# Ordering of the Vector engine's multiply-and-reduce taps in the decode-sample depthwise convolution

A Trainium2 kernel in raw Bass, reviewed for correctness before it was run.

## The reference

~~~python
import math
import jax, jax.numpy as jnp
from jax import lax
import numpy as np
D_MODEL = 1024
BATCH = 1
SEQ = 512
DEPTH = 1
DEC_BATCH = 8
DEC_SEQ = 4
PAST_LEN = 1024
PAGE_SIZE = 128
D_CONV = D_MODEL // 2
CONV_W = 31
N_HEADS = 16
HEAD_DIM = D_MODEL // N_HEADS
N_KV_HEADS = 4
KV_GROUP = N_HEADS // N_KV_HEADS
IDX_HEADS = 8
IDX_DIM = 64
TOPK_MAX = 256
Q_BLOCK = 128
ROPE_THETA = 500000.0
ROPE_FRAC = 4
PEER_HEADS = 8
PEER_NKEYS = 128
PEER_N_EXPERTS = PEER_NKEYS * PEER_NKEYS
PEER_DQ = 128
PEER_TOPK = 16
PEER_BLOCK = 128
ALPHA = (2.0 * DEPTH) ** 0.25
BETA = (8.0 * DEPTH) ** -0.25
LN_EPS = 1e-5
kernel_name = 'gated_conformer_dsa_peer_decoder_step'
def _proj_layout():
    sizes = (2 * D_CONV, N_HEADS * HEAD_DIM, N_KV_HEADS * HEAD_DIM, N_KV_HEADS * HEAD_DIM,
             IDX_HEADS * IDX_DIM, IDX_DIM, IDX_HEADS, D_MODEL, D_MODEL)
    pts, acc = [], 0
    for s in sizes[:-1]:
        acc += s
        pts.append(acc)
    return sizes, pts
def layer_norm(x, g, b):
    xf = x.astype(jnp.float32)
    mu = jnp.mean(xf, axis=-1, keepdims=True)
    var = jnp.mean(jnp.square(xf - mu), axis=-1, keepdims=True)
    return ((xf - mu) * lax.rsqrt(var + LN_EPS) * g + b).astype(x.dtype)
def partial_rope(x, pos):
    d = x.shape[-1]
    r = d // ROPE_FRAC
    half = r // 2
    inv = jnp.power(ROPE_THETA, -jnp.arange(half, dtype=jnp.float32) / half)
    ang = pos.astype(jnp.float32)[:, None] * inv
    cos = jnp.cos(ang)[:, None, :]
    sin = jnp.sin(ang)[:, None, :]
    x1 = x[..., :half].astype(jnp.float32)
    x2 = x[..., half:r].astype(jnp.float32)
    rot = jnp.concatenate([x1 * cos - x2 * sin, x2 * cos + x1 * sin], axis=-1)
    return jnp.concatenate([rot.astype(x.dtype), x[..., r:]], axis=-1)
def glu(z):
    a, b = jnp.split(z, 2, axis=-1)
    return a * jax.nn.sigmoid(b)
def project_inputs(x, pos, w_in):
    N, T, _ = x.shape
    _, pts = _proj_layout()
    z = jnp.einsum('ntd,dc->ntc', x, w_in)
    glu_in, q, k, v, qi, ki, wi, g_conv, g_attn = jnp.split(z, pts, axis=-1)
    u = glu(glu_in)
    q = partial_rope(q.reshape(N, T, N_HEADS, HEAD_DIM), pos)
    k = partial_rope(k.reshape(N, T, N_KV_HEADS, HEAD_DIM), pos)
    v = v.reshape(N, T, N_KV_HEADS, HEAD_DIM)
    qi = partial_rope(qi.reshape(N, T, IDX_HEADS, IDX_DIM), pos)
    ki = partial_rope(ki[:, :, None, :], pos)[:, :, 0, :]
    return u, q, k, v, qi, ki, wi, g_conv, g_attn
def conformer_conv(u, prev, conv_w, conv_b, conv_ln_g, conv_ln_b, w_conv_out):
    full = jnp.concatenate([prev, u], axis=1)
    y = lax.conv_general_dilated(full, conv_w[:, None, :], window_strides=(1,), padding='VALID',
                                 dimension_numbers=('NWC', 'WIO', 'NWC'),
                                 feature_group_count=D_CONV) + conv_b
    y = jax.nn.silu(layer_norm(y, conv_ln_g, conv_ln_b))
    out = jnp.einsum('ntc,cd->ntd', y, w_conv_out)
    return out, full[:, -(CONV_W - 1):]
def indexer_scores(qi, wi, ki):
    s = jax.nn.relu(jnp.einsum('nqhd,nld->nqhl', qi, ki).astype(jnp.float32))
    w = wi.astype(jnp.float32) * (IDX_HEADS * IDX_DIM) ** -0.5
    return jnp.einsum('nqh,nqhl->nql', w, s)
def select_keys(score, qpos, topk):
    kpos = jnp.arange(score.shape[-1], dtype=jnp.int32)
    adm = kpos[None, None, :] <= qpos[None, :, None]
    top_s, idx = lax.top_k(jnp.where(adm, score, -jnp.inf), topk)
    return idx, jnp.isfinite(top_s)
def sparse_attend(q, ks, vs, valid):
    N, tq = q.shape[:2]
    qg = q.reshape(N, tq, N_KV_HEADS, KV_GROUP, HEAD_DIM)
    s = jnp.einsum('nqhgd,nqkhd->nqhgk', qg, ks).astype(jnp.float32) * HEAD_DIM ** -0.5
    s = jnp.where(valid[:, :, None, None, :], s, -jnp.inf)
    p = jax.nn.softmax(s, axis=-1)
    o = jnp.einsum('nqhgk,nqkhd->nqhgd', p.astype(vs.dtype), vs)
    return o.reshape(N, tq, N_HEADS * HEAD_DIM)
_gather_rows = jax.vmap(lambda a, i: jnp.take(a, i, axis=0))
def attn_prompt(q, k, v, qi, ki, wi):
    N, T = q.shape[:2]
    topk = min(TOPK_MAX, T // 4)
    nb = T // Q_BLOCK
    pos = jnp.arange(T, dtype=jnp.int32)
    def blocks(a):
        return a.reshape((N, nb, Q_BLOCK) + a.shape[2:]).swapaxes(0, 1)
    def body(xs):
        qb, qib, wib, pb = xs
        idx, valid = select_keys(indexer_scores(qib, wib, ki), pb, topk)
        return sparse_attend(qb, _gather_rows(k, idx), _gather_rows(v, idx), valid)
    o = lax.map(body, (blocks(q), blocks(qi), blocks(wi), pos.reshape(nb, Q_BLOCK)))
    return o.swapaxes(0, 1).reshape(N, T, N_HEADS * HEAD_DIM)
def attn_sample(q, k_new, v_new, qi, ki_new, wi, cache_k, cache_v, cache_kidx, page_table):
    N, tq = q.shape[:2]
    past = page_table.shape[1] * PAGE_SIZE
    L = past + tq
    topk = min(TOPK_MAX, L // 4)
    ki_past = cache_kidx[page_table].reshape(N, past, IDX_DIM)
    ki_all = jnp.concatenate([ki_past, ki_new.astype(ki_past.dtype)], axis=1)
    qpos = past + jnp.arange(tq, dtype=jnp.int32)
    idx, valid = select_keys(indexer_scores(qi, wi, ki_all), qpos, topk)
    in_past = (idx < past)[..., None, None]
    pidx = jnp.minimum(idx, past - 1)
    n_idx = jnp.arange(N, dtype=jnp.int32)[:, None, None]
    phys = page_table[n_idx, pidx // PAGE_SIZE]
    slot = pidx % PAGE_SIZE
    nidx = jnp.clip(idx - past, 0, tq - 1)
    ks = jnp.where(in_past, cache_k[phys, slot], _gather_rows(k_new, nidx))
    vs = jnp.where(in_past, cache_v[phys, slot], _gather_rows(v_new, nidx))
    return sparse_attend(q, ks, vs, valid)
def peer_ffn(x2, peer_w_query, peer_keys1, peer_keys2, peer_u, peer_v):
    n = x2.shape[0]
    qh = jnp.einsum('nd,dhk->nhk', x2, peer_w_query)
    q1, q2 = qh[..., :PEER_DQ // 2], qh[..., PEER_DQ // 2:]
    s1 = jnp.einsum('nhk,hmk->nhm', q1, peer_keys1).astype(jnp.float32)
    s2 = jnp.einsum('nhk,hmk->nhm', q2, peer_keys2).astype(jnp.float32)
    t1, i1 = lax.top_k(s1, PEER_TOPK)
    t2, i2 = lax.top_k(s2, PEER_TOPK)
    cand = (t1[..., :, None] + t2[..., None, :]).reshape(n, PEER_HEADS, PEER_TOPK * PEER_TOPK)
    cidx = (i1[..., :, None] * PEER_NKEYS + i2[..., None, :]).reshape(n, PEER_HEADS, PEER_TOPK * PEER_TOPK)
    ts, j = lax.top_k(cand, PEER_TOPK)
    eidx = jnp.take_along_axis(cidx, j, axis=-1)
    g = jax.nn.softmax(ts, axis=-1)
    u = peer_u[eidx]
    v = peer_v[eidx]
    a = jax.nn.gelu(jnp.einsum('nd,nhed->nhe', x2, u).astype(jnp.float32), approximate=False)
    return jnp.einsum('nhe,nhed->nd', (g * a).astype(v.dtype), v)
def merge_and_channel_mix(x, conv_out, attn_out, g_conv, g_attn, w_out, ln1_g, ln1_b,
                          peer_w_query, peer_keys1, peer_keys2, peer_u, peer_v, ln2_g, ln2_b, blocked):
    m = jax.nn.sigmoid(g_conv) * conv_out + jax.nn.sigmoid(g_attn) * attn_out
    h = layer_norm(ALPHA * x + jnp.einsum('ntd,de->nte', m, w_out), ln1_g, ln1_b)
    N, T, D = h.shape
    h2 = h.reshape(N * T, D)
    fn = lambda hb: peer_ffn(hb, peer_w_query, peer_keys1, peer_keys2, peer_u, peer_v)
    if blocked:
        f = lax.map(fn, h2.reshape(-1, PEER_BLOCK, D)).reshape(N * T, D)
    else:
        f = fn(h2)
    return layer_norm(ALPHA * h + f.reshape(N, T, D), ln2_g, ln2_b)
def setup_inputs(seed: int = 0) -> dict:
    key = jax.random.key(seed)
    ks = jax.random.split(key, 24)
    n_pages = PAST_LEN // PAGE_SIZE
    n_used = DEC_BATCH * n_pages
    n_pool = n_used + max(1, n_used // 4)
    nrm = lambda k, shape: jax.random.normal(k, shape, dtype=jnp.float32)
    sizes, _ = _proj_layout()
    col_scale = jnp.concatenate([jnp.full((s,), sc, dtype=jnp.float32) for s, sc in
                                 zip(sizes, (1.0, 1.0, 1.0, BETA, 1.0, 1.0, 1.0, 1.0, 1.0))])
    page_table = jax.random.permutation(ks[0], n_pool)[:n_used].reshape(DEC_BATCH, n_pages).astype(jnp.int32)
    return {
        'x_prompt': nrm(ks[1], (BATCH, SEQ, D_MODEL)),
        'x_sample': nrm(ks[2], (DEC_BATCH, DEC_SEQ, D_MODEL)),
        'cache_k': nrm(ks[3], (n_pool, PAGE_SIZE, N_KV_HEADS, HEAD_DIM)),
        'cache_v': nrm(ks[4], (n_pool, PAGE_SIZE, N_KV_HEADS, HEAD_DIM)) * BETA,
        'cache_kidx': nrm(ks[5], (n_pool, PAGE_SIZE, IDX_DIM)),
        'state_conv': nrm(ks[6], (DEC_BATCH, CONV_W - 1, D_CONV)) * 0.5,
        'page_table': page_table,
        'w_in': nrm(ks[7], (D_MODEL, sum(sizes))) * D_MODEL ** -0.5 * col_scale,
        'conv_w': nrm(ks[8], (CONV_W, D_CONV)) * CONV_W ** -0.5,
        'conv_b': nrm(ks[9], (D_CONV,)) * 0.01,
        'conv_ln_g': 1.0 + 0.05 * nrm(ks[10], (D_CONV,)),
        'conv_ln_b': 0.01 * nrm(ks[11], (D_CONV,)),
        'w_conv_out': nrm(ks[12], (D_CONV, D_MODEL)) * D_CONV ** -0.5 * BETA,
        'w_out': nrm(ks[13], (D_MODEL, D_MODEL)) * D_MODEL ** -0.5 * BETA,
        'ln1_g': 1.0 + 0.05 * nrm(ks[14], (D_MODEL,)),
        'ln1_b': 0.01 * nrm(ks[15], (D_MODEL,)),
        'peer_w_query': nrm(ks[16], (D_MODEL, PEER_HEADS, PEER_DQ)) * D_MODEL ** -0.5,
        'peer_keys1': nrm(ks[17], (PEER_HEADS, PEER_NKEYS, PEER_DQ // 2)) * (PEER_DQ // 2) ** -0.5,
        'peer_keys2': nrm(ks[18], (PEER_HEADS, PEER_NKEYS, PEER_DQ // 2)) * (PEER_DQ // 2) ** -0.5,
        'peer_u': nrm(ks[19], (PEER_N_EXPERTS, D_MODEL)) * D_MODEL ** -0.5,
        'peer_v': nrm(ks[20], (PEER_N_EXPERTS, D_MODEL)) * BETA,
        'ln2_g': 1.0 + 0.05 * nrm(ks[21], (D_MODEL,)),
        'ln2_b': 0.01 * nrm(ks[22], (D_MODEL,)),
    }
def reference(x_prompt, x_sample, cache_k, cache_v, cache_kidx, state_conv, page_table,
              w_in, conv_w, conv_b, conv_ln_g, conv_ln_b, w_conv_out, w_out, ln1_g, ln1_b,
              peer_w_query, peer_keys1, peer_keys2, peer_u, peer_v, ln2_g, ln2_b):
    yp, ys = x_prompt, x_sample
    for _ in range(DEPTH):
        T = yp.shape[1]
        pos_p = jnp.arange(T, dtype=jnp.int32)
        u, q, k_p, v_p, qi, kidx_p, wi, gc, ga = project_inputs(yp, pos_p, w_in)
        prev0 = jnp.zeros((yp.shape[0], CONV_W - 1, D_CONV), u.dtype)
        conv_o, conv_p = conformer_conv(u, prev0, conv_w, conv_b, conv_ln_g, conv_ln_b, w_conv_out)
        attn_o = attn_prompt(q, k_p, v_p, qi, kidx_p, wi)
        yp = merge_and_channel_mix(yp, conv_o, attn_o, gc, ga, w_out, ln1_g, ln1_b, peer_w_query,
                                   peer_keys1, peer_keys2, peer_u, peer_v, ln2_g, ln2_b, True)
        past = page_table.shape[1] * PAGE_SIZE
        pos_s = past + jnp.arange(ys.shape[1], dtype=jnp.int32)
        u, q, k_s, v_s, qi, kidx_s, wi, gc, ga = project_inputs(ys, pos_s, w_in)
        conv_o, conv_s = conformer_conv(u, state_conv.astype(u.dtype), conv_w, conv_b, conv_ln_g,
                                        conv_ln_b, w_conv_out)
        attn_o = attn_sample(q, k_s, v_s, qi, kidx_s, wi, cache_k, cache_v, cache_kidx, page_table)
        ys = merge_and_channel_mix(ys, conv_o, attn_o, gc, ga, w_out, ln1_g, ln1_b, peer_w_query,
                                   peer_keys1, peer_keys2, peer_u, peer_v, ln2_g, ln2_b, False)
    return (yp, ys, k_p, v_p, kidx_p, conv_p, k_s, v_s, kidx_s, conv_s)
_drawn_inputs = setup_inputs
def setup_inputs(seed=0):
    import zlib
    import numpy as np
    out = dict(_drawn_inputs(seed))
    spreads = {}
    factors = {'conv_b': 4.539, 'conv_ln_b': 6.29, 'ln2_b': 5.67}
    for name, (base, spread) in spreads.items():
        noise = np.random.default_rng([zlib.crc32(name.encode()), seed]).standard_normal(out[name].shape)
        drawn = base * np.exp(spread * noise) if base else spread * noise
        out[name] = __import__('jax').numpy.asarray(drawn.astype(out[name].dtype))
    for name, factor in factors.items():
        out[name] = (out[name] * factor).astype(out[name].dtype)
    return out
~~~

## The kernel before

This version failed with a data race:

~~~text
RaceCondition: Single-core race (core 0)
WRITE(soft_score) without proper synchronization with prior op READ(soft_score) which is DVE instruction #2307, but this WRITE is only synchronized with DVE instructions through #2306.
Prior Instruction I-16403 : DVE TensorReduce wait:S[dve_chain4]>=2 out=[dt.float32@conv_acc_set:[[512, 128], [4, 16]]] in=[dt.float32@soft_score_set+2560:[[3072, 128], [31, 16], [1, 31]]] op=AluOpType.add axis=AxisListType.X  update:S[dve_chain4]++1
Current Instruction I-16404 : DVE TensorTensor out=[dt.float32@soft_score_set+2560:[[3072, 128], [1, 496]]] in=[dt.float32@queries_set+1:[[1536, 128], [34, 16], [1, 31]], dt.float32@conv_p_set:[[136, 128], [34, 2], [0, 8], [1, 31]]] op=AluOpType.mult  update:S[dve_chain4]++1
~~~

Parts that the change does not touch are left out, as marked.

~~~python
from contextlib import ExitStack
import itertools
import numpy as np
import concourse.bass as bass
from concourse import mybir
F32 = mybir.dt.float32
U32 = mybir.dt.uint32
I32 = mybir.dt.int32
ALU = mybir.AluOpType
ACT = mybir.ActivationFunctionType
AX = mybir.AxisListType
P = 128
D_MODEL = 1024
SEQ = 512
N_TILES = SEQ // P
DEC_BATCH, DEC_SEQ = 8, 4
N_SAMPLE = DEC_BATCH * DEC_SEQ
N_TOKENS = SEQ + N_SAMPLE
PAST_LEN, PAGE = 1024, 128
N_PAGES = PAST_LEN // PAGE
N_POOL = 80
D_CONV, CONV_W = 512, 31
N_HEADS, HEAD_DIM, N_KV = 16, 64, 4
KV_GROUP = N_HEADS // N_KV
D_KV = N_KV * HEAD_DIM
IDX_HEADS, IDX_DIM = 8, 64
ROPE_THETA, ROPE_DIM = 500000.0, 16
TOPK_PROMPT = min(256, SEQ // 4)
L_SAMPLE = PAST_LEN + DEC_SEQ
TOPK_SAMPLE = min(256, L_SAMPLE // 4)
PEER_HEADS, PEER_NKEYS, PEER_DQ, PEER_TOPK = 8, 128, 128, 16
SLOTS = PEER_HEADS * PEER_TOPK
ALPHA = 2.0 ** 0.25
LN_EPS = 1e-5
ATT_SCALE = HEAD_DIM ** -0.5
IDX_SCALE = (IDX_HEADS * IDX_DIM) ** -0.5
KC = D_MODEL // P
CC = D_CONV // P
MASKED = -1.0e30
TAKEN = -3.0e38
TAKEN_LIMIT = -2.0e38
Z_A, Z_B = 0, D_CONV
Z_Q = Z_B + D_CONV
Z_K = Z_Q + N_HEADS * HEAD_DIM
Z_QI = Z_K + D_KV
Z_KI = Z_QI + IDX_HEADS * IDX_DIM
Z_V = Z_KI + IDX_DIM
Z_WI = Z_V + D_KV
Z_GC = Z_WI + IDX_HEADS
Z_GA = Z_GC + D_MODEL
Z_COLS = Z_GA + D_MODEL
N_ROT = (Z_V - Z_Q) // HEAD_DIM
HEAD_AT = [(2 * (i // 8) + i % 2) * KV_GROUP + i // 2 % KV_GROUP for i in range(N_HEADS)]
BLK = 512
N_BLK = Z_COLS // BLK
BLK_REST = Z_COLS - N_BLK * BLK
PLACES, W_PLACES, END_PLACES = 11, 6, 8
QUAD, N_QUADS, LONE = 32, 4, 2
CONV_PARAMS = CONV_W + 3
QB = 2 * DEC_SEQ
HALF = P // 2
DEC_PAIRS = DEC_BATCH // 2
S_HEADS = PEER_HEADS // 4
# ... lines 64 to 66 left out
def _build(nc, io, ctx):
    class Chain:
        def __init__(self, eng, semaphore):
            self.eng, self.sem, self.n = eng, semaphore, 0
        def mark(self, ins):
            ins.then_inc(self.sem, 1)
            self.n += 1
            return self.n
        def until(self, n):
            self.eng.wait_ge(self.sem, n)
        def link(self, ins):
            self.until(self.mark(ins))
    def sb(name, cols, parts=P, dt=F32):
        return ctx.enter_context(nc.sbuf_tensor(name, [parts, cols], dt))
# ... lines 81 to 91 left out
    N_PAIRS, IDX_PAIRS, KV_PAIRS = N_HEADS // 2, IDX_HEADS // 2, N_KV // 2
# ... lines 93 to 106 left out
    U_COLS = CC * (P + CONV_W - 1)
# ... lines 108 to 121 left out
    bank = [ctx.enter_context(nc.psum_tensor(f"bank{i}", [P, BLK], F32)) for i in range(4)]
    acc = ctx.enter_context(nc.psum_tensor("acc", [P, D_MODEL], F32))
    wide = ctx.enter_context(nc.psum_tensor("wide", [P, D_MODEL], F32))
    s_bank = bank[0:2]
    t_bank = bank[2:4]
    zs = nc.dram_tensor("z_rows", (N_TILES + 1, P, Z_COLS), F32, kind="Internal").ap()
    att_s = nc.dram_tensor("att_sample", (DEC_BATCH, HALF, HEAD_DIM), F32, kind="Internal").ap()
    h_s = nc.dram_tensor("h_sample", (N_SAMPLE, D_MODEL), F32, kind="Internal").ap()
    N_HALVES = 2 * N_BLK + 1
# ... lines 131 to 135 left out
    W_SLOTS = 4
# ... lines 137 to 140 left out
    COLS_W = 2 * QUAD - 1
# ... lines 142 to 199 left out
    def sem(name):
        return ctx.enter_context(nc.semaphore(name))
# ... lines 202 to 313 left out
    K_COLS = L_SAMPLE
    KV_COLS = PAST_LEN * D_KV // P
# ... lines 316 to 327 left out
    smp_sel = conv_acc[:, P + 64:2 * P].rearrange("p (r n) -> p r n", r=2)
    smp_taps = soft_score[:, 2560:2560 + 2 * DEC_BATCH * CONV_W].rearrange("p (c b k) -> p c b k", c=2, b=DEC_BATCH)
    smp_qbd = soft_score[:, 2184:2440].rearrange("p (r j n) -> p r j n", r=2, j=2)
    def query_block(rows, r, half):
# ... lines 332 to 343 left out
    smp_stat = small[:, 176:190]
    smp_acc3 = conv_acc[:, 0:CC * N_SAMPLE].rearrange("p (c b n) -> p c b n", c=CC, b=DEC_BATCH)
    smp_acc = conv_acc[:, 0:CC * N_SAMPLE].rearrange("p (c n) -> p c n", c=CC)
    page_s = small[0:1, 192:192 + DEC_BATCH * N_PAGES].bitcast(I32)
    S_T = N_TILES
    block = ctx.enter_context(nc.Block())
    GROUPS = 6
    LAST = N_TILES - 1
    Q_SLOTS = SLOTS // 4
    MIXED_FROM, SLOT_US, LANDING, LANDING_MIXED = 580.0, 1.4, 9.0, 13.0
    EARLY_V, SLOW_U = (5 * P // 8, P // 4, P // 4, P // 4), 24
# ... lines 355 to 380 left out
    FETCHES = list(fetches())
# ... lines 382 to 395 left out
    CLOCK_T = ((0.0, 0.0), (0.012, 10.0), (0.02, 12.0), (0.05, 22.0), (0.09, 36.0), (0.2, 75.0), (0.48, 160.0),
# ... lines 397 to 399 left out
    CLOCK_S = ((0.0, 0.0), (0.04, 32.0), (0.21, 72.0), (0.48, 190.0), (0.84, 300.0), (1.18, 370.0), (1.3, 385.0))
# ... lines 401 to 412 left out
    UNIT = 11.5
    N_TARGETS = N_TILES
# ... lines 415 to 420 left out
    SKIPPED = {4: (0, Z_QI - 4 * BLK), 5: (Z_KI - 5 * BLK, BLK)}
# ... lines 422 to 435 left out
    Z_EARLY = 7 * BLK
# ... lines 437 to 440 left out
    AT_IDX, AT_TOPK, AT_ATT, AT_TAIL, AT_PEER = 0.05, 0.09, 0.20, 0.48, 0.71
    AT_S_SUM, AT_S_TOPK, AT_S_ATT, AT_S_TAIL, AT_S_END = 0.04, 0.21, 0.48, 0.84, 1.18
    S_ROUNDS, S_PER_ROUND = 2, 4
    S_IDX_STEP = (AT_S_TOPK - AT_S_SUM) / S_ROUNDS
    S_ATT_STEP = (AT_S_TAIL - AT_S_ATT) / (DEC_PAIRS + 0.2)
# ... lines 446 to 467 left out
    HOMES = dict(homes())
# ... lines 469 to 1459 left out
    def _(dve):
        chains = [Chain(dve, x) for x in dve_chain]
        ln2 = Chain(dve, ln2_chain)
        V = nc.vector
# ... lines 1464 to 1473 left out
        def turn(chain, n, first, heads):
# ... lines 1475 to 1483 left out
            chain.link(V.tensor_tensor(with_sin[:, :, half:], x[:, :, 0:half], sin[1], ALU.mult))
            return V.tensor_tensor(x, with_cos, with_sin, ALU.add)
        def take_top(chain, values, rounds, lo, hi):
            top = top8[0:values.shape[0], :]
# ... lines 1488 to 1493 left out
        def norm(chain, dst, src, n, width, number, second=False):
            st, mv, rs = (f_stats, f_mean_var, f_rstd) if second else (stats, mean_var, rstd)
            k = width // BLK
            for i in range(k):
                m = chain.mark(V.bn_stats(st[0:n, 6 * i:6 * i + 6], src[0:n, i * BLK:(i + 1) * BLK]))
            chain.until(m)
            chain.link(V.bn_aggr(mv[0:n, :], st[0:n, 0:6 * k]))
            V.tensor_scalar(mv[0:n, 1:2], mv[0:n, 1:2], LN_EPS, None,
                            ALU.add).then_inc(var2_ready if second else var_ready, 1)
            dve.wait_ge(std2_ready if second else std_ready, number + 1)
            chain.link(V.reciprocal(rs[0:n, :], rs[0:n, :]))
# ... lines 1505 to 1508 left out
            dve.wait_ge(conv_t, t + 1)
            norm(chain, conv_n, t_bank[0], n, D_CONV, 2 * t).then_inc(conv_normed, 1)
            yield conv_at(0.54, n)
            if t:
                dve.wait_ge(gates_ready, t)
            else:
                dve.wait_ge(z_taken, N_BLK + 1)
            dve.wait_ge(conv_mm, t + 1)
            gc = zt[0:n, Z_GC:Z_GC + D_MODEL]
            chain.link(V.tensor_tensor(gc, gc, wide[0:n, :], ALU.mult))
        def tail(t, tokens_here):
            chain, n = chains[t], tokens_here
            att, gc, ga = (zt[0:n, z:z + D_MODEL] for z in (Z_Q, Z_GC, Z_GA))
            yield tail_at(0.541, tokens_here)
            chain.link(V.tensor_tensor(ga, ga, att, ALU.mult))
            V.tensor_tensor(gc, gc, ga, ALU.add).then_inc(merged, 1)
            yield tail_at(0.62, tokens_here)
            dve.wait_ge(out_mm, t + 1)
            dve.wait_ge(x_in, 32 * t + 32)
            h_t = h_of[t % 2]
            h = h_t[0:n, :]
            chain.link(V.scalar_tensor_tensor(h, h, ALPHA, wide[0:n, :], ALU.mult, ALU.add))
            chain.link(norm(chain, h_t, h_t, n, D_MODEL, 2 * t + 1))
            yield tail_at(0.63, tokens_here)
            chain.link(V.tensor_tensor(h, h, ln_gb[0:n, 0, :], ALU.mult))
            V.tensor_tensor(h, h, ln_gb[0:n, 1, :], ALU.add).then_inc(h_ready, 1)
            yield tail_at(AT_PEER, tokens_here)
            dve.wait_ge(key_copied, 4 * t + (2 if t == S_T else 4))
            e, gate = e_of[place_of(t)], g_of[place_of(t)]
            heads, keys, n = (S_HEADS, sk_s, P) if t == S_T else (PEER_HEADS, sk, n)
            for hd in range(heads):
                lo, span = PEER_TOPK * hd, 0.034 * PEER_HEADS / heads
                at = AT_PEER + span * hd
                for side in range(2):
                    yield tail_at(at + 0.2 * span * side, tokens_here)
                    s, tv, ti = keys[0:n, hd, side, :], top_v[0:n, hd, side, :], top_i[0:n, hd, side, :]
                    chain.link(V.max(tv[:, 0:8], s))
                    chain.mark(V.max_index(ti[:, 0:8], tv[:, 0:8], s))
                    chain.link(V.match_replace(s, tv[:, 0:8], s, TAKEN))
                    chain.link(V.max(tv[:, 8:16], s))
                    m = chain.mark(V.max_index(ti[:, 8:16], tv[:, 8:16], s))
                chain.until(m)
                yield tail_at(at + 0.4 * span, tokens_here)
                chain.mark(V.tensor_copy(top_if[0:n, hd], top_i[0:n, hd]))
                chain.link(V.tensor_tensor(
                    cand[0:n, hd].rearrange("p (i j) -> p i j", i=PEER_TOPK),
                    top_v[0:n, hd, 0, :].unsqueeze(2).to_broadcast([n, PEER_TOPK, PEER_TOPK]),
                    top_v[0:n, hd, 1, :].unsqueeze(1).to_broadcast([n, PEER_TOPK, PEER_TOPK]), ALU.add))
                s = cand[0:n, hd, :]
                chain.link(V.max(c_val[0:n, lo:lo + 8], s))
                chain.mark(V.max_index(c_idx[0:n, lo:lo + 8], c_val[0:n, lo:lo + 8], s))
                chain.link(V.match_replace(s, c_val[0:n, lo:lo + 8], s, TAKEN))
                yield tail_at(at + 0.6 * span, tokens_here)
                chain.link(V.max(c_val[0:n, lo + 8:lo + 16], s))
                chain.link(V.max_index(c_idx[0:n, lo + 8:lo + 16], c_val[0:n, lo + 8:lo + 16], s))
                both = lambda x: x[0:n, :].rearrange("p (k s) -> p k s", s=2)
                chain.mark(V.tensor_scalar(both(c_rowu)[:, :, 0], c_idx[0:n, lo:lo + 16], 4, None,
                                           ALU.logical_shift_right))
                chain.link(V.tensor_scalar(both(c_rowu)[:, :, 1], c_idx[0:n, lo:lo + 16], 15, None, ALU.bitwise_and))
                chain.link(V.tensor_copy(c_row[0:n, :], c_rowu[0:n, :]))
                yield tail_at(at + 0.8 * span, tokens_here)
                rows, pairs = 2 * PEER_TOPK, onehot[0:n, :].rearrange("p (x j) -> p x j", j=PEER_TOPK)
                chain.link(V.tensor_tensor(pairs, c_row[0:n, :].unsqueeze(2).to_broadcast([n, rows, PEER_TOPK]),
                                           iota16[0:n, :].unsqueeze(1).to_broadcast([n, rows, PEER_TOPK]),
                                           ALU.is_equal))
                by_slot = onehot[0:n, :].rearrange("p (k x) -> p k x", k=PEER_TOPK)
                numbers = top_if[0:n, hd].rearrange("p s j -> p (s j)")
                chain.link(V.tensor_tensor(by_slot, by_slot,
                                           numbers.unsqueeze(1).to_broadcast([n, PEER_TOPK, rows]), ALU.mult))
                chain.link(V.tensor_reduce(c_found[0:n, :], pairs, AX.X, ALU.add))
                if hd == 0 and t:
                    dve.wait_ge(e_trans, t)
                chain.link(V.scalar_tensor_tensor(eidx_f[0:n, lo:lo + 16], both(c_found)[:, :, 0], float(PEER_NKEYS),
                                                  both(c_found)[:, :, 1], ALU.mult, ALU.add))
                V.tensor_copy(e[0:n, lo:lo + 16], eidx_f[0:n, lo:lo + 16]).then_inc(routed, 1)
            yield tail_at(0.985, tokens_here)
            by_head = lambda x: x[:, 0:heads * PEER_TOPK].rearrange("p (h k) -> p h k", h=heads)
            val3 = by_head(c_val)
            V.tensor_tensor(by_head(logits), val3, val3[:, :, 0:1].to_broadcast([P, heads, PEER_TOPK]),
                            ALU.subtract).then_inc(logits_ready, 1)
            yield tail_at(0.99, tokens_here)
            dve.wait_ge(exp_ready, t + 1)
            g3 = by_head(gate)
            chain.link(V.tensor_reduce(g_sum[:, 0:heads], g3, AX.X, ALU.add))
            chain.link(V.reciprocal(g_inv[:, 0:heads], g_sum[:, 0:heads]))
            V.tensor_tensor(g3, g3, g_inv[:, 0:heads].unsqueeze(2).to_broadcast([P, heads, PEER_TOPK]),
                            ALU.mult).then_inc(gated, 1)
        def taps(t, lo, hi):
            chain, last = chains[t], [0] * CC
            for k in range(CONV_W):
                yield lo + (hi - lo) * k / CONV_W
                if k == 0:
                    dve.wait_ge(t_copied, 1 if t == 0 else groups_before(t) + GROUPS)
                for c in range(CC):
                    src = uT3[:, c, k:k + P]
                    if k == 0:
                        ins = V.tensor_scalar(ca3[:, c, :], src, cp[:, c, 0:1], cp[:, c, CONV_W:CONV_W + 1], ALU.mult,
                                              ALU.add)
                    else:
                        chain.until(last[c])
                        ins = V.scalar_tensor_tensor(ca3[:, c, :], src, cp[:, c, k:k + 1], ca3[:, c, :], ALU.mult,
                                                     ALU.add)
                    last[c] = chain.mark(ins)
            chain.until(max(last))
        def scaled_taps(t):
            for k in range(CONV_W):
                yield tap_at(k)
                if k == 0:
                    dve.wait_ge(t_copied, groups_before(t) + GROUPS)
                    if t == 1:
                        dve.wait_ge(z_stored_b[1], blocks_stored(N_BLK + 1, 1))
                if taps_before(t) + k >= 2:
                    dve.wait_ge(tap_added, taps_before(t) + k - 1)
                V.tensor_tensor(scaled_of[k % 2], uT3[:, :, k:k + P], cp[:, :, k:k + 1].to_broadcast([P, CC, P]),
                                ALU.mult).then_inc(tap_scaled, 1)
        def attention(t, lo, hi):
            seen, per = (t + 1) * P, heads_per_group(t, N_HEADS)
            n_groups, before = N_HEADS // per, att_before(t)
            step, chain = (hi - lo) / n_groups, chains[t]
            for g in range(n_groups):
                yield lo + (g - 0.5) * step
                if g >= 2:
                    dve.wait_ge(p_trans, before + g - 1)
                dve.wait_ge(qk_mm, before + g + 1)
                for k in range(per):
                    h, cols = g * per + k, slice(k * seen, (k + 1) * seen)
                    m = chain.mark(V.tensor_tensor_reduce(out=sc2[:, g % 2, cols], in0=s_bank[g % 2][:, cols],
                                                          in1=bias[:, 0:seen], scale=1.0, scalar=TAKEN, op0=ALU.add,
                                                          op1=ALU.max, accum_out=row_max[:, h:h + 1]))
                chain.until(m)
                heads = slice(g * per, (g + 1) * per)
                V.tensor_scalar(neg_max[:, heads], row_max[:, heads], -ATT_SCALE, None, ALU.mult).then_inc(maxed, 1)
        def attention_0(t):
            yield 0.29
            dve.wait_ge(z_taken, 6)
            chains[t].link(turn(chains[t], P, Z_Q, N_HEADS + N_KV))
            turn(chains[t], P, Z_KI, 1).then_inc(roped, 1)
            yield from attention(t, 0.34, 0.47)
        def front(t):
            seen, per = (t + 1) * P, heads_per_group(t, N_HEADS)
            n_groups, before = N_HEADS // per, att_before(t)
            chain = chains[t]
            if t == 0:
                yield 0.0
                dve.wait_ge(z_loaded, loads_of(0))
                chain.link(V.tensor_copy(bias[:, 0:seen], causal[:, 0:seen]))
                dve.wait_ge(z_taken, 2)
                gated_rows(P)
                yield from merge(taps(t, 0.03, 0.34), attention_0(t))
                V.nop().then_inc(conv_done, 1)
            else:
                yield 0.012
                rotate(t, P)
                yield AT_IDX
                chain.link(V.tensor_scalar(wi_s[:, :], zt[:, Z_WI:Z_WI + IDX_HEADS], IDX_SCALE, None, ALU.mult))
                per_idx = heads_per_group(t, IDX_HEADS)
                for x in range(IDX_HEADS):
                    yield AT_IDX + 0.005 * x + 0.002
                    g, k = x // per_idx, x % per_idx
                    h = head_of(g, k, per_idx)
                    dve.wait_ge(idx_relu, idx_before(t) + g + 1)
                    V.scalar_tensor_tensor(score[:, 0:seen], sc2[:, g % 2, k * seen:(k + 1) * seen], wi_s[:, h:h + 1],
                                           causal[:, 0:seen] if x == 0 else score[:, 0:seen], ALU.mult,
                                           ALU.add).then_inc(idx_used, 1)
                    dve.wait_ge(idx_used, (t - 1) * IDX_HEADS + x + 1)
                yield from take_top(chain, score[:, 0:seen], TOPK_PROMPT // 8, AT_TOPK + 0.005, AT_ATT - 0.01)
                chain.link(V.tensor_scalar(bias[:, 0:seen], score[:, 0:seen], TAKEN_LIMIT, MASKED, ALU.is_gt, ALU.mult))
                chain.link(V.tensor_tensor(bias[:, 0:seen], bias[:, 0:seen], causal[:, 0:seen], ALU.add))
                yield from merge(attention(t, AT_ATT, AT_TAIL), scaled_taps(t))
            yield AT_TAIL + 0.001
            dve.wait_ge(pv_mm, before + n_groups)
            chain.link(V.reciprocal(row_inv[:, :], row_sum[:, :]))
            V.tensor_tensor(zt[:, Z_Q:Z_Q + D_MODEL].rearrange("p (h d) -> p h d", h=N_HEADS),
                            wide[:, :].rearrange("p (h d) -> p h d", h=N_HEADS),
                            row_inv[:, :].unsqueeze(2).to_broadcast([P, N_HEADS, HEAD_DIM]),
                            ALU.mult).then_inc(att_ready, 1)
            yield from conv(t, P)
            yield from tail(t, P)
        def front_sample():
            n, chain = N_SAMPLE, chains[S_T]
            yield 0.0
            dve.wait_ge(z_loaded, loads_of(S_T))
            V.tensor_copy(smp_wi.rearrange("p (k h q) -> p k h q", k=S_PER_ROUND, h=IDX_HEADS),
                          zt[0:n, Z_WI:Z_WI + IDX_HEADS].unsqueeze(1).unsqueeze(3).to_broadcast(
                              [n, S_PER_ROUND, IDX_HEADS, DEC_SEQ])).then_inc(s_wi, 1)
            rotate(S_T, n)
            yield 0.04
            dve.wait_ge(s_wit, 1)
            dve.wait_ge(page_in, 16 * 2)
            dve.wait_ge(sel_in, 16 * S_PER_ROUND)
            for r in range(S_ROUNDS):
                V.scalar_tensor_tensor(smp_wb[r], wide[:, BLK:BLK + n], IDX_SCALE, smp_sel[:, r, :], ALU.mult,
                                       ALU.mult).then_inc(s_wsel, 1)
            dve.wait_ge(t_copied, groups_before(N_TILES) + 5)
            for x in range(2 * DEC_SEQ):
                c, q = x // DEC_SEQ * 2, x % DEC_SEQ
                yield AT_S_SUM + 0.01 + x * 0.05 * S_IDX_STEP
                chain.link(V.tensor_tensor(smp_taps, smp_uT[:, c:c + 2, :, q:q + CONV_W],
                                           cp[:, c:c + 2, 0:CONV_W].unsqueeze(2).to_broadcast([P, 2, DEC_BATCH, CONV_W]),
                                           ALU.mult))
                m = chain.mark(V.tensor_reduce(smp_acc3[:, c:c + 2, :, q], smp_taps, AX.X, ALU.add))
            chain.until(m)
            V.tensor_tensor(smp_acc, smp_acc, cp[:, :, CONV_W:CONV_W + 1].to_broadcast([P, CC, n]),
                            ALU.add).then_inc(conv_done, 1)
            yield AT_S_TOPK
            dve.wait_ge(s_idx_sum, S_ROUNDS)
            chain.mark(V.tensor_copy(smp_score[:, 0:2 * BLK], wide[0:n, :]))
            chain.link(V.tensor_copy(smp_score[:, 2 * BLK:], t_bank[1][0:n, 0:DEC_SEQ]))
            V.nop().then_inc(s_summed_out, 1)
            yield from merge(conv(S_T, n),
                             (take_top(chain, smp_score, TOPK_SAMPLE // 8, AT_S_TOPK + 0.001, AT_S_ATT - 0.02)))
            chain.link(V.tensor_scalar(smp_score, smp_score, TAKEN_LIMIT, MASKED, ALU.is_gt, ALU.mult))
            new = smp_score[:, PAST_LEN:]
            V.tensor_tensor(new, new, smp_causal, ALU.add).then_inc(s_bias, 1)
            def maximum(b):
                dve.wait_ge(s_qk, b + 1)
                V.tensor_reduce(smp_stat[:, 0:1], s_bank[0][:, :], AX.X, ALU.max)
                V.tensor_reduce(smp_stat[:, 1:2], s_bank[1][:, :], AX.X, ALU.max)
                chain.link(V.tensor_reduce(smp_stat[:, 2:3], t_bank[0][:, 0:DEC_SEQ], AX.X, ALU.max))
                chain.link(V.tensor_reduce(smp_stat[:, 3:4], smp_stat[:, 0:3], AX.X, ALU.max))
                V.tensor_scalar(smp_stat[:, 4:5], smp_stat[:, 3:4], -ATT_SCALE, None, ALU.mult).then_inc(s_max, 1)
            yield AT_S_ATT
            maximum(0)
            for p in range(DEC_PAIRS):
                yield AT_S_ATT + (p + 0.5) * S_ATT_STEP
                dve.wait_ge(s_exp, p + 1)
                chain.link(V.tensor_reduce(smp_stat[:, 8:9], smp_stat[:, 5:8], AX.X, ALU.add))
                chain.link(V.reciprocal(smp_stat[:, 9:10], smp_stat[:, 8:9]))
                yield AT_S_ATT + (p + 0.9) * S_ATT_STEP
                if p + 1 < DEC_PAIRS:
                    maximum(p + 1)
                    yield AT_S_ATT + (p + 1.1) * S_ATT_STEP
                dve.wait_ge(s_pv, p + 1)
                if p:
                    dve.wait_ge(s_rows, 128 * p)
                V.tensor_scalar(smp_o, wide[:, BLK:BLK + D_KV], smp_stat[:, 9:10], None, ALU.mult).then_inc(s_o, 1)
            yield AT_S_TAIL
            dve.wait_ge(scratch_in, 16 * DEC_BATCH)
            yield from tail(S_T, n)
        def weigh(v):
            n = Q_SLOTS if v == S_T else SLOTS
            dve.wait_ge(gelued, v + 1)
            if v:
                dve.wait_ge(w_trans, v)
            gates = g_of[place_of(v)]
            V.tensor_tensor(w_v[:, 0:n], gelu_a[:, 0:n], gates[:, 0:n], ALU.mult).then_inc(weighted, 1)
        def dot(t, s):
            place, landed, _ = HOMES["u", t, s]
            h = h_of[place_of(t)]
            if t == S_T and s == 0:
                dve.wait_ge(scratch_in, 16 * (DEC_BATCH + 4))
            dve.wait_ge(row_in[place], landed)
            if s == 0 and t:
                dve.wait_ge(gelued, t)
            V.tensor_tensor_reduce(out=ring[:, place, :], in0=ring[:, place, :], in1=h, scale=1.0,
                                   scalar=0.0, op0=ALU.mult, op1=ALU.add,
                                   accum_out=dots[:, s:s + 1]).then_inc(dotted, 1)
        def finish(v, params, y):
            if v < LAST:
                yield finish_at(v)
            dve.wait_ge(summed, sums_before(v) + tokens(v))
            if v == LAST:
                dve.wait_ge(y_stored, 16 * LAST)
            acc_v = wide if v == S_T else acc
            V.tensor_copy(y, acc_v[:, :]).then_inc(acc_taken, 1)
            dve.wait_ge(acc_taken, v + 1)
            if v < LAST:
                yield finish_at(v) + LN2_LAG
            ln2.link(norm(ln2, y, y, P, D_MODEL, v, True))
            dve.wait_ge(ln2_in, 16 * min(v + 1, LAST))
            ln2.link(V.tensor_tensor(y, y, params[:, 0, :], ALU.mult))
            V.tensor_tensor(y, y, params[:, 1, :], ALU.add).then_inc(y_ready, 1)
        def mixer():
            for at, table, tile, number in uses():
                yield at
                if table == "u":
                    dot(tile, number)
                    if number == (Q_SLOTS if tile == S_T else SLOTS) - 1:
                        weigh(tile)
                if (table, tile, number) == ("v", LAST, P - 1):
                    run(finish(LAST, ln2_ring, y_ring))
        dve.wait_ge(consts_in, 64)
        V.tensor_scalar(alpha_id, ident[:, :], ALPHA, None, ALU.mult).then_inc(alpha_ready, 1)
        run(*(timed(front(t), t) for t in range(N_TILES)), timed(front_sample(), S_T), mixer(),
            *(finish(t, ln2_soft, soft[:, 0:D_MODEL]) for t in range(LAST - 1)),
            finish(LAST - 1, ln2_ring, y_ring))
        run(finish(S_T, ln2_ring, ring[:, 0, :]))
def _rope_tables():
    half = ROPE_DIM // 2
    inv = np.power(np.float32(ROPE_THETA), -np.arange(half, dtype=np.float32) / np.float32(half)).astype(np.float32)
    pos = np.zeros((N_TILES + 1, P), np.float32)
    pos[:N_TILES] = np.arange(SEQ).reshape(N_TILES, P)
    pos[N_TILES, :N_SAMPLE] = PAST_LEN + np.arange(N_SAMPLE) % DEC_SEQ
    angle = (pos[:, :, None] * inv).astype(np.float32)
    cos, sin = np.cos(angle), np.sin(angle)
    return np.concatenate([cos, cos, -sin, sin], -1).astype(np.float32)
def kernel(**inputs):
    import concourse.bacc as bacc
    from concourse.bass_utils import run_bass_kernel_spmd
    a = {k: np.asarray(v) for k, v in inputs.items()}
    f = np.float32
    def chunks(w):
        c = w.shape[0] // P
        return np.ascontiguousarray(w.reshape(c, P, -1).transpose(1, 0, 2).reshape(P, -1))
    x = np.zeros((N_TILES + 1, P, D_MODEL), f)
    x[:N_TILES] = a["x_prompt"].reshape(N_TILES, P, D_MODEL)
    x[N_TILES, :N_SAMPLE] = a["x_sample"].reshape(N_SAMPLE, D_MODEL)
    tokens = x.reshape(-1, D_MODEL)
    q0 = 2 * D_CONV
    k0 = q0 + N_HEADS * HEAD_DIM
    v0 = k0 + D_KV
    qi0 = v0 + D_KV
    ki0 = qi0 + IDX_HEADS * IDX_DIM
    wi0 = ki0 + IDX_DIM
    w = a["w_in"]
    q_cols = [w[:, q0 + h * HEAD_DIM:q0 + (h + 1) * HEAD_DIM] for h in HEAD_AT]
    w = np.concatenate([w[:, :q0], *q_cols, w[:, k0:v0], w[:, qi0:wi0], w[:, v0:qi0], w[:, wi0:]], 1)
    wb = w[:, :N_BLK * BLK].reshape(KC, P, N_BLK, BLK).transpose(2, 1, 0, 3)
    conv_params = np.concatenate([a["conv_w"], a["conv_b"][None], a["conv_ln_g"][None], a["conv_ln_b"][None]], 0).T
    keys = np.concatenate([a["peer_keys1"].transpose(2, 0, 1), a["peer_keys2"].transpose(2, 0, 1)], 0)
    state = np.zeros((DEC_BATCH, CONV_W - 1 + DEC_SEQ, D_CONV), f)
    state[:, :CONV_W - 1] = a["state_conv"]
    query, key = np.arange(SEQ).reshape(N_TILES, P, 1), np.arange(SEQ)
    causal = np.where(key <= query, f(0), f(MASKED)).astype(f)
    n = np.arange(N_SAMPLE)
    causal_sample = np.where(np.arange(DEC_SEQ)[None] <= (n % DEC_SEQ)[:, None], f(0), f(MASKED)).astype(f)
    batch, row_q = np.arange(DEC_BATCH), np.arange(P) % QB % DEC_SEQ
    spread = (n[:, None, None] == batch[None, :, None] * DEC_SEQ + row_q[None, None, :]).astype(f)
    choose = (n[None, None, :] == batch[None, :, None] * DEC_SEQ + (n % DEC_SEQ)[:, None, None]).astype(f)
    def tokens_T(lo, hi):
        return chunks(np.ascontiguousarray(tokens[lo:hi].T)).reshape(P, KC, -1)
    arrays = {
        "xT_a": tokens_T(0, P),
        "xT_b": tokens_T(P, 3 * P),
        "xT_c0": tokens_T(3 * P, SEQ),
        "xT_c1": tokens_T(SEQ, SEQ + N_SAMPLE),
        "x_rows": x,
        "w_in": np.ascontiguousarray(wb),
        "w_in_rest": np.ascontiguousarray(w[:, N_BLK * BLK:].reshape(KC, P, -1).transpose(1, 0, 2)),
        "w_conv_out": chunks(a["w_conv_out"]),
        "w_out": chunks(a["w_out"]),
        "w_query": chunks(a["peer_w_query"].reshape(D_MODEL, -1)),
        "peer_keys": np.ascontiguousarray(keys.reshape(P, -1)),
        "conv_params": chunks(np.ascontiguousarray(conv_params)),
        "ln1": np.stack([a["ln1_g"], a["ln1_b"]]),
        "ln2": np.stack([a["ln2_g"], a["ln2_b"]]),
        "rope": _rope_tables(),
        "causal": causal,
        "causal_sample": causal_sample,
        "spread": np.ascontiguousarray(spread.reshape(N_SAMPLE, -1)),
        "choose": np.ascontiguousarray(choose.reshape(N_SAMPLE, -1)),
        "ident": np.eye(P, dtype=f),
        "iota16": np.tile(np.arange(PEER_TOPK, dtype=f), (P, 1)),
        "quarter": np.tile(np.eye(N_SAMPLE, dtype=f), (4, 1)),
        "page_table": a["page_table"].reshape(1, -1),
        "state_T": chunks(np.ascontiguousarray(state.transpose(2, 0, 1).reshape(D_CONV, -1))),
        "state_conv": a["state_conv"],
        "cache_kT": np.ascontiguousarray(
            a["cache_k"].reshape(N_POOL, PAGE, 2, P).transpose(0, 3, 2, 1).reshape(N_POOL, P, -1)),
        "cache_v": a["cache_v"].reshape(N_POOL, PAGE, D_KV),
        "kidx_T": np.ascontiguousarray(a["cache_kidx"].transpose(0, 2, 1)),
        "peer_u": a["peer_u"],
        "peer_v": a["peer_v"],
    }
    outputs = {
        "y_prompt": (N_TILES, P, D_MODEL),
        "y_sample": (N_SAMPLE, D_MODEL),
        "k_prompt": (N_TILES, P, D_KV),
        "v_prompt": (N_TILES, P, D_KV),
        "kidx_prompt": (N_TILES, P, IDX_DIM),
        "conv_prompt": (CONV_W - 1, D_CONV),
        "k_sample": (N_SAMPLE, D_KV),
        "v_sample": (N_SAMPLE, D_KV),
        "kidx_sample": (N_SAMPLE, IDX_DIM),
        "conv_sample": (DEC_BATCH, CONV_W - 1, D_CONV),
    }
    nc = bacc.Bacc("TRN2", target_bir_lowering=False, num_devices=1)
    io = {}
    for name, array in arrays.items():
        io[name] = nc.dram_tensor(name, array.shape, mybir.dt.from_np(array.dtype), kind="ExternalInput").ap()
    for name, shape in outputs.items():
        io[name] = nc.dram_tensor(name, shape, F32, kind="ExternalOutput").ap()
    build(nc, io)
    r = run_bass_kernel_spmd(nc, [arrays], core_ids=[0]).results[0]
    return (
        r["y_prompt"].reshape(1, SEQ, D_MODEL),
        r["y_sample"].reshape(DEC_BATCH, DEC_SEQ, D_MODEL),
        r["k_prompt"].reshape(1, SEQ, N_KV, HEAD_DIM),
        r["v_prompt"].reshape(1, SEQ, N_KV, HEAD_DIM),
        r["kidx_prompt"].reshape(1, SEQ, IDX_DIM),
        r["conv_prompt"].reshape(1, CONV_W - 1, D_CONV),
        r["k_sample"].reshape(DEC_BATCH, DEC_SEQ, N_KV, HEAD_DIM),
        r["v_sample"].reshape(DEC_BATCH, DEC_SEQ, N_KV, HEAD_DIM),
        r["kidx_sample"].reshape(DEC_BATCH, DEC_SEQ, IDX_DIM),
        r["conv_sample"],
    )
~~~

## The change

The sample rows' 31-tap depthwise convolution runs on the Vector engine as eight multiply-and-reduce pairs, one for each pair of channel chunks and each query position. All eight pairs share one scratch area, `smp_taps`. The change links every reduction to the sample's chain semaphore, so the next trip's multiply starts only after the previous reduction has finished reading the scratch. The separate wait after the loop becomes unnecessary, because the last link already provides it.

~~~diff
--- before.py
+++ after.py
@@ -1705,10 +1705,9 @@
                 yield AT_S_SUM + 0.01 + x * 0.05 * S_IDX_STEP
                 chain.link(V.tensor_tensor(smp_taps, smp_uT[:, c:c + 2, :, q:q + CONV_W],
                                            cp[:, c:c + 2, 0:CONV_W].unsqueeze(2).to_broadcast([P, 2, DEC_BATCH, CONV_W]),
                                            ALU.mult))
-                m = chain.mark(V.tensor_reduce(smp_acc3[:, c:c + 2, :, q], smp_taps, AX.X, ALU.add))
-            chain.until(m)
+                chain.link(V.tensor_reduce(smp_acc3[:, c:c + 2, :, q], smp_taps, AX.X, ALU.add))
             V.tensor_tensor(smp_acc, smp_acc, cp[:, :, CONV_W:CONV_W + 1].to_broadcast([P, CC, n]),
                             ALU.add).then_inc(conv_done, 1)
             yield AT_S_TOPK
             dve.wait_ge(s_idx_sum, S_ROUNDS)
~~~

## The check

The check is the build for the chip, then a run in the instruction-level simulator with its race detector on. The run must end, and the outputs must be finite and agree with the reference within bounds. The ways it can end:

A. it passes
B. a data race: two accesses to the same memory (SBUF, PSUM or DRAM) that nothing orders, a PSUM bank conflict among them
C. a semaphore race: a wait that different increments can meet, or an increment or clear that is not ordered with a wait and can change what the wait sees
D. deadlock or hang: instructions wait on each other for ever, whether the build finds the cycle, the simulator stops, or the run times out
E. NaN or inf turns up in an output or on the way
F. wrong values: finite, but they differ from the reference by more than the check allows
G. a read of memory that was never written or still holds another tile's data, or an access out of bounds
H. the build refuses the kernel: no space, an operand or instruction that the hardware rules do not allow, or a check of the builder such as low-precision accumulation
I. the chip stops the program with an error

## The review, before the run

**The reported race.** `smp_taps` is `soft_score[:, 2560:3056]`, a single buffer written on all eight trips. Before the change, trip x=1's multiply followed trip x=0's `chain.mark(V.tensor_reduce(...))` with no wait, so the DVE was synchronised only through #2306 while the read was #2307. `chain.link` is `self.until(self.mark(ins))`, so DVE now waits for the reduction's own increment before the next multiply issues. The wait is needed even on one engine: the Trainium skill's "VectorE: DVE Perf Modes" says the pipeline drain is not a data-visibility fence.

**Both directions in the loop.** Multiply to reduce (RAW) was already linked. Reduce to the next multiply (WAR) is now linked. No other hazard on the scratch remains inside the loop.

**Counts.** The tool message shows the x=0 reduction waiting for `dve_chain4>=2`, so one mark preceded the loop. The eight trips then add 16 marks, each waited for at its own value. `mark` still increments once per instruction, so later `until` targets on this chain do not shift. DVE waits only on increments it has already issued, so no cycle can form.

**After the loop.** `V.tensor_tensor(smp_acc, smp_acc, ...)` reads all eight reductions. The old `chain.until(m)` is gone, but the x=7 link waits for the same last value. `m` is not used later in `front_sample`. `conv_done` is still raised by the bias add itself, so PE sees finished data.

**Shapes and layout.** c takes 0 and 2, and q takes 0..3. The product has 2·8·31 = 496 elements, and 2560+496 = 3056 is within 3072. `smp_uT` rows hold 34 positions and q+31 is at most 34. The reduce writes 16 elements at stride 4 into `conv_acc` columns 0..127, in order (c, b, q), which is token order b·4+q. `smp_sel` sits at columns 192..255, so there is no overlap. The earlier version built with these same operands.

**Numerics.** The multiply uses conv columns 0..30 and the bias is column 31. That matches the reference convolution, with only the fp32 summation order differing.

**Cross-engine order before the loop.** The x=0 multiply and reduce went through the detector without complaint about their own scratch write, `queries` read or `conv_acc` write. Later trips touch the same tensors behind the same `t_copied` wait. Trips x≥4 read chunks 2 and 3 of `smp_uT` for the first time. They are safe if the five groups waited for cover all four chunks, which the left-out copy code decides.

**After the convolution.** In `merge(conv(S_T, n), take_top(...))` both generators use one chain on one in-order engine, so a later link also covers earlier instructions. In `maximum`, the first two reductions have no mark, but the third is linked and covers them. Reuse of `smp_stat[:, 9:10]` is covered by the link on the `8:9` reduction issued after the previous `smp_o` scale. `smp_o` itself waits for `s_rows` before it is overwritten.

**Least trusted place.** The choice of `soft_score[:, 2560:3056]` deserves the least trust. The earlier run stopped at x=1, so nothing later has been exercised together with this scratch. If ACT, PE or a DMA uses those columns during the sample's index phase, or `finish(0)` or `finish(1)` loads parameters there late, a second race would appear. The visible neighbour `smp_qbd` ends at 2440 and `finish(LAST - 1, ...)` was moved to `ln2_ring`. Nothing shown overlaps, but several views of this tensor are left out.

**Other classes.** No new PSUM access, tile size or instruction form is added. The state tensor is padded with zeros at the four new positions, so no NaN source is visible there.

Chances: A 0.74, B 0.12, C 0.02, D 0.03, E 0.01, F 0.05, G 0.02, H 0.005, I 0.005.

Forecast: A

## The result

The version passed the check. It also gave the right result on a Trainium2 chip.

## Why

**The scratch between trips.** All eight trips write one buffer, `smp_taps`, which is `soft_score[:, 2560:3056]`. In the failed run the write starts at `soft_score_set+2560` and reads `queries_set+1` with `conv_p_set` at offset 0. That is c=0 and q=1, so trip x=1. The prior read writes `conv_acc_set` at offset 0 with stride 4, which is trip x=0's reduction.

In the earlier code that reduction was only marked. The next wait on this chain that covered it was the link placed after trip x=1's multiply, which is too late for that multiply's own write, so the multiply was synchronised through #2306 while the read was #2307. Now `chain.link(V.tensor_reduce(smp_acc3[:, c:c + 2, :, q], smp_taps, AX.X, ALU.add))` raises the chain semaphore at completion and makes DVE wait for that value before anything later on the engine. The failing run against this one decides the point, since this line and the removed wait are the only differences.

**Inside a trip.** The multiply was already linked. The failed message shows the result: the reduction carries `wait:S[dve_chain4]>=2`. The reduction therefore reads finished products.

**After the loop.** The bias add reads every column of `smp_acc`, and the removed `chain.until(m)` used to protect that read. The last trip's link waits for the same value, so nothing is lost. Removing that wait while keeping `mark` in the loop would have left the bias add's read of `conv_acc` behind an unordered write.

**Counts.** `link` is `self.until(self.mark(ins))`, so it marks once, as the old line did. The multiply's target of 2 means one earlier mark on this chain. Eight trips add sixteen, for 17 after the loop in both versions. Later targets on `dve_chain4` do not move. Each new wait is for an increment by an instruction DVE has already issued, so the change adds no cycle.

**Interleaving.** Each trip begins with a `yield`, so `run` may place other generators' DVE instructions between a reduction and the next multiply. A wait emitted there by chance could have hidden the fault on some trips. The link makes the order independent of what lands in the gap.

**Layout and numbers.** The product has 2·8·31 = 496 columns, ending at 3056 of 3072. Windows end at q+31, at most 34, the row length of `smp_uT`. The reduction writes 16 values at stride 4, giving columns in (c, b, q) order, which is what the bias add and the token order need. Only the summation order differs from the reference convolution.

**Small slips, not run.** Linking only some trips would leave the same write-after-read on the others. Columns 31 to 33 of each `cp` chunk hold the bias and the layer-norm parameters, so the tap slice has to stop at `CONV_W`.

**Not settled.** The pass shows that no order missing elsewhere was detected. It does not show which left-out lines protect the other views of `soft_score`, nor who consumes `conv_done`. No run isolates those places.

## On a chip

This version also gave the right result on a Trainium2 chip, which adds one correct run on silicon. It does not show which left-out lines order the other views of `soft_score`, and it does not cover every timing. The Trainium skill's "VectorE: DVE Perf Modes" page measures stale same-engine reads after a write when no semaphore stands between them. Whether the earlier write-after-read would have corrupted data on silicon is not shown.

## The review in hindsight

The forecast was right. The step that decided it was "`chain.link` is `self.until(self.mark(ins))`, so DVE now waits for the reduction's own increment before the next multiply issues", together with the check that "the x=7 link waits for the same last value" as the removed wait. The remark that DVE waits only on increments it has already issued answered the deadlock question for the new waits, and the unchanged mark count showed that later targets do not move.

There are two real but small flaws. The review supports the wait with the page's remark that the drain is not a visibility fence. That measurement is of reads after writes, while the reported hazard is a write after a read. The need for the wait here rests on the race message and the earlier failure. The review also says "so PE sees finished data", although no line shown names the engine that waits on `conv_done`. What the code does show is only that the increment rides on the bias add itself.

Its least trusted place, the choice of `soft_score` columns, was a fair suspicion and did not come true in this run.

## What to carry to other kernels

When a loop reuses one scratch buffer on one engine, check both directions: the producer before its reader, and the reader before the next trip's producer. A wait after the loop orders the final consumer and nothing between trips, and a wait placed after the next trip's write comes too late for that write. Here the race detector reported the gap even for two instructions in order on one queue. When a mark becomes a link, confirm that the increment count stays the same and that the last link covers whatever a removed wait protected.
